# A change to a kernel

A Trainium2 kernel in raw Bass. Each change is traced through the code before it is run; then its result is given, and at the end why.

## The inputs

From the reference program:

~~~python
D_MODEL = 1024
BATCH = 1
SEQ = 256
DEPTH = 2
GRID_W = 64
CTX_LEN = 256
N_MOD = 9
D_FF = 2816
EPS = 1e-6
ROPE_BASE = 10000.0
RET_WIDTH = D_MODEL // 2
RET_HEADS = 4
RET_HEAD_DIM = RET_WIDTH // RET_HEADS
RET_CHUNK = 128
S5_WIDTH = D_MODEL - RET_WIDTH
S5_GROUP = 16
S5_GROUPS = S5_WIDTH // S5_GROUP
S5_STATE = 64
S5_DT_MIN = 0.001
S5_DT_MAX = 0.1
AB_IN_WIDTH = 4 * RET_WIDTH + S5_WIDTH
NA_HEADS = 16
NA_HEAD_DIM = D_MODEL // NA_HEADS
NA_KH_MAX = 8
NA_KW = 16
NA_QBLOCK_W = 16
NA_KSPAN_W = 2 * NA_KW
NEG_INF = -1e30
kernel_name = "hybrid_retention_s5_natten_macaron_dit"
~~~

The reference program's inputs, by name, type and shape:

~~~text
x: float32 [1, 256, 1024]
c: float32 [1, 1024]
ctx: float32 [1, 256, 1024]
c_ctx: float32 [1024]
w_mod: float32 [2, 1024, 9216]
b_mod: float32 [2, 9216]
norm_g: float32 [2, 3, 1024]
ffn_w1: float32 [2, 2, 1024, 5632]
ffn_w2: float32 [2, 2, 2816, 1024]
w_in_ab: float32 [1, 1024, 2560]
w_out_ab: float32 [1, 1024, 1024]
ret_decay_logit: float32 [1, 2, 4]
s5_lam_re: float32 [1, 2, 32, 64]
s5_lam_im: float32 [1, 2, 32, 64]
s5_log_dt: float32 [1, 2, 32]
s5_b_re: float32 [1, 2, 32, 64, 16]
s5_b_im: float32 [1, 2, 32, 64, 16]
s5_c_re: float32 [1, 2, 32, 16, 64]
s5_c_im: float32 [1, 2, 32, 16, 64]
s5_d: float32 [1, 512]
s5_glu_w: float32 [1, 512, 512]
s5_glu_b: float32 [1, 512]
na_w_qkv: float32 [1, 1024, 3072]
na_w_o: float32 [1, 1024, 1024]
na_rpb: float32 [1, 16, 15, 31]
final_g: float32 [1024]
~~~

## The kernel

This version passes the check below. Parts that the changes do not touch are left out, as marked.

~~~python
from contextlib import ExitStack
import numpy as np
import concourse.bass as bass
from concourse import mybir
F32 = mybir.dt.float32
F32R = mybir.dt.float32r
ALU = mybir.AluOpType
ACT = mybir.ActivationFunctionType
AX = mybir.AxisListType
P = 128
D = 1024
KT = D // P
NCTX = 256
NLAT = 256
T = NCTX + NLAT
HALVES = ((0, 0, NCTX), (1, NCTX, T))
FF = 2816
BLOCKS = (12, 10)
# ... lines 19 to 27 left out
SEGMENTS = (
# ... lines 29 to 33 left out
    + [(f"ffn3.{s}", n) for s, n in (("up0", 12), ("down0", 8), ("up1", 10), ("down1", 8))]
)
BASE, SIZE, ORDER = {}, {}, []
_n = 0
for _name, _count in SEGMENTS:
    BASE[_name], SIZE[_name] = _n, _count
    ORDER.append(_name)
    _n += _count
# ... lines 42 to 48 stand in the diff
    if _name in MOD_BESIDE:
        MOD_LOADS[_name] = tuple(_at)
        for _slot in range(MOD_BESIDE[_name][1]):
# ... lines 52 to 92 left out
def weight_tiles(x):
    tiles = np.zeros((TILES, P, 2048), np.float32)
# ... lines 95 to 103 left out
    w_in = column_tiles(x["w_in_ab"][0], 256)
# ... lines 105 to 109 left out
    for n, segment in enumerate(("na_q", "na_k", "na_v")):
# ... lines 111 to 114 left out
    out = {"tiles": weight_tiles(x)}
# ... lines 116 to 141 left out
    at = hd * RELH * RELW + (5 - p // GRID_W + r) * RELW - 48 + p % GRID_W + c
# ... lines 143 to 145 left out
def program(nc, i, out):
# ... lines 147 to 149 left out
    with ExitStack() as ctx:
        def sem(name):
            return ctx.enter_context(nc.semaphore(name))
        def sbuf(name, shape, dt=F32, scope=ctx):
            return scope.enter_context(nc.sbuf_tensor(name, shape, dt))
# ... lines 155 to 163 left out
        a_hi = sbuf("a_hi", [P, KT, T], F32R)
        a_lo = sbuf("a_lo", [P, KT, T], F32R)
        w_raw = sbuf("w_raw", [P, 2, 2048])
        w_hi = sbuf("w_hi", [P, 2, 2048], F32R)
        w_lo = sbuf("w_lo", [P, 2, 2048], F32R)
# ... lines 169 to 174 left out
        modv = sbuf("modv", [P, 2 * CHUNKS, 2])
        mod_acc = sbuf("mod_acc", [P, 2, 2, 2])
# ... lines 177 to 182 stand in the diff
        gate = sbuf("gate", [P, 2, KT])
        kint = sbuf("kint", [P, 32], mybir.dt.int32)
        sbuf("rows_gap", [P, 16])
        ps_all = ctx.enter_context(nc.psum_tensor("ps_all", [P, 4, 512], F32))
        ps = [ps_all[:, 2 * n:2 * n + 2] for n in range(2)]
        banks = ctx.enter_context(nc.psum_tensor("banks", [P, 4, 512], F32))
        bank = [banks[:, n] for n in range(4)]
        ps_sum = bank[3]
        glu_to = [[ps[0][:, 0, :], ps[0][:, 1, :]], [bank[2][:], bank[0][:]]]
        with ExitStack() as ffn:
            g_hi = sbuf("g_hi", [P, BLOCKS[0], T], F32R, ffn)
            g_lo = sbuf("g_lo", [P, BLOCKS[0], T], F32R, ffn)
            sil = sbuf("sil", [P, 2, T], F32, ffn)
            gated = sbuf("gated", [P, 2, T], F32, ffn)
# ... lines 197 to 202 stand in the diff
            cond_pad = sbuf("cond_pad", [P, KT, 32], F32, start)
        with ExitStack() as beside_up1:
# ... lines 205 to 208 left out
        with ExitStack() as end:
# ... lines 210 to 255 left out
        cond_ready = sem("cond_ready")
        w_in = [sem("w_in0"), sem("w_in1")]
        hi_ready, lo_ready, hi_half = sem("hi_ready"), sem("lo_ready"), sem("hi_half")
        pe_done = sem("pe_done")
        ps_free = [sem("ps_free0"), sem("ps_free1")]
# ... lines 261 to 267 left out
        sil_ready, g_split = sem("sil_ready"), sem("g_split")
# ... lines 269 to 275 left out
        g_hi_ready, normed_lat = sem("g_hi_ready"), sem("normed_lat")
        dve_chain = sem("dve_chain")
# ... lines 278 to 282 left out
        ret_sem = {n: sem("ret_" + n) for n in (
            "loads", "gam_in", "qk", "swapped", "by_cos", "rope", "gam", "exp1", "slope", "least", "cross", "exp2", "mask", "s", "p", "o",
            "osq", "kept", "gated", "sum", "std", "rstd", "spread", "mixed", "cast", "mix", "y_split", "ymix")}
        na_sem = {n: sem("na_" + n) for n in (
            "bias", "masked", "s", "added", "max", "exp", "recip", "scaled", "turned", "copied", "o",
            "hi", "mix")}
        out_stored = sem("out_stored")
        piece_in, piece_hi, piece_lo, piece_stored = sem("piece_in"), sem("piece_hi"), sem("piece_lo"), sem("piece_stored")
        parts_in = [sem("parts_in0"), sem("parts_in1")]
# ... lines 292 to 297 stand in the diff
        FFN_T0 = (0, 0, 0, NCTX)
        LAST_AT = slice(112, 112 + NLAT)
        FFN_AT = [slice(t0, T) for t0 in FFN_T0[:3]] + [LAST_AT]
        NORM_T0 = (0, 0, 0, 0, 0, NCTX, NCTX)
        AFTER_NORM = ("ffn0.up0", "s5_in", "ffn1.up0", "ffn2.up0", "na_k", "ffn3.up0")
        def split_halves(segment, n):
            return n - BASE["ffn3.up0"] - 1 if segment.startswith("ffn3") else None
        def width(segment):
            if "down" in segment:
                return BLOCKS[int(segment[-1])] * P
            return 4 * 256 if segment == "glu" else 2048
        def g_base(segment):
            return 22 * int(segment[3]) + (BLOCKS[0] if segment.endswith("1") else 0)
        def segment_of(n):
            for s in ORDER:
                if BASE[s] <= n < BASE[s] + SIZE[s]:
                    return s
            return None
# ... lines 316 to 320 left out
        PART_BASE = (0, 1, 3, 5, 7, 9, 10)
# ... lines 322 to 357 left out
        def early(value, n):
            return isinstance(value, int) and value < n
# ... lines 360 to 366 left out
        def piece_at(segment, it, slot):
            if segment == "ffn0.up0" and not early(it, 1) and not (isinstance(it, int) and it == 5):
                return 2 * it + slot - 2
            if segment == "ffn0.up1" and early(it, 2):
                return 2 * it + slot + 8
            return None
        piece_raw = scaled[:].rearrange("p s t -> p (s t)")
        piece_high = normed[:].rearrange("p s t -> p (s t)").bitcast(F32R)
# ... lines 375 to 380 stand in the diff
            return k - 2 if 2 <= k < 6 else None
        def turned_after(k):
# ... lines 383 to 385 left out
        def q_(name):
            return pt[:, STATE.index(name), :]
# ... lines 388 to 390 left out
        def mixer_loads(sp, segment, store_tables):
# ... lines 392 to 398 left out
            if segment == "ret_in":
                sp.wait_ge(pe_done, BASE["s5_in"])
# ... lines 401 to 405 left out
            if segment in BIAS_BESIDE:
                sp.wait_ge(pe_done, BASE["na_k"])
                n = 8 * BIAS_BESIDE.index(segment)
# ... lines 409 to 411 left out
        def _(sp):
            def fetch_mod(segment, it, slot):
                u = mod_at(segment, it, slot)
# ... lines 415 to 420 stand in the diff
            def fetch_weights(n, size, slot):
                if not early(n, 2):
                    sp.wait_ge(lo_ready, n - 1)
                src = i["tiles"][bass.ds(n, 1), :, 0:size].rearrange("a p c -> (a p) c")
                sp.dma_start(w_raw[:, slot, 0:size], src).then_inc(w_in[slot], 16)
# ... lines 426 to 435 left out
            def fetch_parts(j):
                sp.wait_ge(pe_done, BASE["ret_in"] + j - 1)
# ... lines 438 to 441 left out
            def retention_input():
                fetch_weights(BASE["ret_in"] + 1, 2048, 1)
                sp.wait_ge(piece_stored, 32 * PIECES)
                for j in range(2, 8):
                    fetch_parts(j)
                    if j <= 3:
                        sp.wait_ge(lo_ready, BASE["ret_in"] + j - 1)
                        sp.dma_start(w_raw[:, j - 2, 0:width("glu")], i["tiles"][BASE["glu"] + j - 2, :, 0:width("glu")]
                                     ).then_inc(w_in[j - 2], 16)
# ... lines 451 to 507 left out
            for segment in ORDER:
# ... lines 509 to 516 left out
                its = SIZE[segment] // 2
                body(segment, 0, its == 1)
                if segment == "ffn0.up0":
                    sp.wait_ge(mod_ready, FIRST_UNITS)
                if segment == "ffn0.down1":
# ... lines 522 to 528 stand in the diff
                    body(segment, 2, False)
                    body(segment, 3, False)
                    body(segment, 4, True)
                    continue
                if segment == "ffn0.down1":
# ... lines 534 to 556 left out
        def _(act):
            passed = [0]
            def split_hi(n, size, slot, count=1, half=None):
                act.wait_ge(w_in[slot], 8 * (n + 2 - slot) - passed[0])
                if not early(n, 2):
                    act.wait_ge(pe_done, n - 1)
                b = 0 if half is None else size // 2
                if half is not None:
                    nc.scalar.activation(w_hi[:, slot, 0:b], w_raw[:, slot, 0:b], ACT.Copy).then_inc(hi_half, 1)
                nc.scalar.activation(w_hi[:, slot, b:size], w_raw[:, slot, b:size], ACT.Copy).then_inc(hi_ready, count)
            def piece_to_high(p):
                if p is not None:
# ... lines 569 to 573 left out
                    nc.scalar.activation(piece_high, piece_raw, ACT.Copy).then_inc(piece_hi, 1)
            def angles(b):
                S = s5_sem
                if b == 0:
                    act.wait_ge(turn_ready, 1)
                    act.wait_ge(pe_done, BASE["ffn0.up1"])
# ... lines 580 to 587 left out
            def sines(b):
# ... lines 589 to 591 left out
                act.wait_ge(S["abs"], b + 1)
                nc.scalar.activation(early_sin[b % 2], early_sin[b % 2], ACT.Sin, scale=-TWO_PI)
                nc.scalar.activation(early_cos[b % 2], early_cos[b % 2], ACT.Sin, bias=half_pi[:, 0:1],
# ... lines 595 to 600 stand in the diff
                    act.wait_ge(pe_done, BASE[segment] + 2 * it + slot + 1)
                    nc.scalar.activation(sil[:, slot, t0:T], ps[slot][:, 0, t0:T], ACT.Silu).then_inc(sil_ready, 1)
                    act.wait_ge(ps_free[slot], BASE[segment] // 2 + it + 1)
                    g = g_hi[:, bass.ds(2 * it + slot, 1), FFN_AT[int(segment[3])]].rearrange("p a t -> p (a t)")
                    nc.scalar.activation(g, gated[:, slot, t0:T], ACT.Copy).then_inc(g_hi_ready, 1)
                def body(it, last):
                    for slot in range(2):
                        nxt = width(segment) if not (last and slot) else width(segment_of(BASE[segment] + SIZE[segment]))
# ... lines 609 to 617 left out
                if opens:
# ... lines 619 to 621 left out
                    if segment in ("ffn0.up0", "ffn1.up0"):
                        act.wait_ge(cond_in, 16 if segment == "ffn0.up0" else 32)
                        nc.scalar.activation(cond[:], cond[:], ACT.Silu).then_inc(cond_ready, 1)
                if segment == "ffn0.up0":
                    body(1, False)
                if segment == "ffn0.up1":
                    for it in range(SIZE[segment] // 2 - 1):
                        body(it, False)
                else:
# ... lines 631 to 636 stand in the diff
                if per == 1:
                    n = (BASE[last_h_tile(k_norm)] + k - slot) // 2
                else:
                    n = (BASE[last_h_tile(k_norm)] + k // 2) // 2
                act.wait_ge(ps_free[slot if per == 1 else (k // 2) % 2], n + 1)
                act.wait_ge(sq_summed, KT * k_norm + k - 1)
                nc.scalar.activation(sq[:, slot, t0:T], h[:, bass.ds(k, 1), t0:T].rearrange("p a t -> p (a t)"),
                                     ACT.Square).then_inc(sq_ready, 1)
            def down(segment):
                nxt = segment_of(BASE[segment] + SIZE[segment])
                k_norm = NORM_BESIDE.get(segment)
                tiles = SIZE[segment]
                def step(t, slot, first=False):
                    if segment == "ab_out" and t == 0:
# ... lines 651 to 658 stand in the diff
                        else:
                            for m in range(2):
                                square(k_norm, 2 * t - 2 + m, m)
                if segment == "ffn0.down0":
                    for t in range(tiles):
                        step(t, t % 2, t == 0)
                        if t % 2:
                            prepare(t // 2)
                elif segment == "ffn0.down1":
                    act.wait_ge(piece_stored, 32 * PIECES)
                    for t in range(tiles):
                        step(t, t % 2, t == 0)
                        if 1 <= t < 5:
# ... lines 672 to 677 stand in the diff
                    with act.Fori(1, tiles // 2 - 1) as it:
                        for slot in range(2):
                            step(2 * it + slot, slot)
                    step(tiles - 2, 0)
                    step(tiles - 1, 1)
                else:
                    for t in range(tiles):
                        step(t, t % 2, t == 0)
            def halved_norm(k_norm):
                n = BASE[AFTER_NORM[k_norm]]
                last = range(norm_first(k_norm), KT)
                def square_half(k, half):
# ... lines 690 to 693 left out
                    else:
                        act.wait_ge(ps_free[1], n // 2)
# ... lines 696 to 712 left out
                act.wait_ge(w_in[1], 8 * (n + 2) - passed[0])
# ... lines 714 to 817 left out
            def mixer0():
                S, R = s5_sem, ret_sem
                base = BASE["ret_in"]
# ... lines 821 to 1010 left out
        def _(dve):
            chain = [0]
            def link(ins):
                chain[0] += 1
                ins.then_inc(dve_chain, 1)
                dve.wait_ge(dve_chain, chain[0])
            def split_lo(n, size, slot, count=1, half=None):
                b = 0 if half is None else size // 2
                if half is not None:
                    dve.wait_ge(hi_half, half)
                    nc.vector.tensor_tensor(w_lo[:, slot, 0:b], w_raw[:, slot, 0:b],
                                            w_hi[:, slot, 0:b].bitcast(F32), ALU.subtract)
                dve.wait_ge(hi_ready, n + 1)
                nc.vector.tensor_tensor(w_lo[:, slot, b:size], w_raw[:, slot, b:size],
                                        w_hi[:, slot, b:size].bitcast(F32), ALU.subtract).then_inc(lo_ready, count)
            def piece_to_low(p):
                if p is not None:
# ... lines 1028 to 1030 left out
                    nc.vector.tensor_tensor(piece_low, piece_raw, piece_high.bitcast(F32), ALU.subtract).then_inc(piece_lo, 1)
            def mod_unit(u, raw, junk, acc, between=None):
# ... lines 1033 to 1043 left out
                nc.vector.tensor_tensor(modv[:, at, :], mod_acc[:, acc],
                                        bias_mod[:, at].rearrange("p (m a) -> p m a", a=1).broadcast_to([P, 2, 2]),
                                        ALU.add).then_inc(mod_ready, 1)
# ... lines 1047 to 1052 left out
                dve.wait_ge(mod_in[slot], 16 * (MOD_LOADS[segment][slot] + it + 1 - begin))
                mod_unit(u, mod_raw[:, slot], mod_junk, slot, between)
            def fraction(b):
# ... lines 1056 to 1062 stand in the diff
                    dve.wait_ge(sil_ready, g_base(segment) + 2 * it + slot + 1)
                    nc.vector.tensor_tensor(gated[:, slot, t0:T], sil[:, slot, t0:T], ps[slot][:, 1, t0:T],
                                            ALU.mult).then_inc(ps_free[slot], 1)
                def low(j, slot):
                    dve.wait_ge(g_hi_ready, g_base(segment) + j + 1)
                    hi, lo = [x[:, bass.ds(j, 1), FFN_AT[int(segment[3])]].rearrange("p a t -> p (a t)") for x in (g_hi, g_lo)]
                    nc.vector.tensor_tensor(lo, gated[:, slot, t0:T], hi.bitcast(F32), ALU.subtract).then_inc(g_split, 1)
                def body(it, last):
                    for slot in range(2):
                        nxt = width(segment) if not (last and slot) else width(segment_of(BASE[segment] + SIZE[segment]))
# ... lines 1073 to 1089 left out
                if segment in ("ffn0.up0", "ffn1.up0"):
                    dve.wait_ge(cond_ready, 2 if segment == "ffn0.up0" else 3)
# ... lines 1092 to 1101 left out
            def residual(n, slot, at, pair, t0, gated_by=gate):
                dve.wait_ge(pe_done, n + 1)
                for m in range(pair):
                    for half, b, e in halves(t0):
                        ins = nc.vector.scalar_tensor_tensor(
# ... lines 1107 to 1109 left out
                ins.then_inc(ps_free[slot], 1)
            def down(segment):
                f, b = int(segment[3]), int(segment[-1])
                if b == 0:
                    dve.wait_ge(mod_ready, (col(NORM_OF[f], 2) + KT) // 2)
                    for v in range(2):
                        ins = nc.vector.tensor_scalar(gate[:, v, :], modv[:, col(NORM_OF[f], 2):col(NORM_OF[f], 2) + KT, v],
                                                      0.5, None, ALU.mult)
                    link(ins)
                nxt = segment_of(BASE[segment] + SIZE[segment])
                def body(it, last):
                    for slot in range(2):
                        n = BASE[segment] + 2 * it + slot
# ... lines 1123 to 1131 stand in the diff
                            t = 2 * it + slot
                            if 2 <= t < 6:
                                finished(t - 2)
                            if 1 <= t < 5:
                                least(t - 1)
                            if t in (0, 1, 3, 5):
# ... lines 1138 to 1144 stand in the diff
                    with dve.Fori(0, SIZE[segment] // 2 - 1) as it:
                        body(it, False)
                body(SIZE[segment] // 2 - 1, True)
            def halved_norm(k_norm):
                n = BASE[AFTER_NORM[k_norm]]
                g = (k_norm // 3) * 24 + (k_norm % 3) * KT
                def residual_half(half):
                    b, e = HALVES[half][1:]
                    for k in range(norm_first(k_norm), KT):
                        ins = nc.vector.scalar_tensor_tensor(
                            h[:, k, b:e], closing_to(k_norm, k - norm_first(k_norm), half), gate[:, half, k:k + 1],
                            h[:, k, b:e], ALU.mult, ALU.add)
                    ins.then_inc(h_half if half == 0 else ps_free[1], 1)
                def root_mean_half(half):
# ... lines 1159 to 1163 left out
                    nc.vector.tensor_reduce(total[:, 2 * half:2 * half + 2], parts[:, 2 * half:2 * half + 2], AX.X,
                                            ALU.add).then_inc(total_ready, 1)
                    dve.wait_ge(std_ready, PART_BASE[k_norm] + half + 1)
                    nc.vector.reciprocal(rstd[:, 2 * half:2 * half + 2], std[:, 2 * half:2 * half + 2]).then_inc(rstd_ready, 1)
                def scale(k, half):
# ... lines 1169 to 1171 left out
                    nc.vector.scalar_tensor_tensor(ahead[k % 4][:, b:e], h[:, k, b:e], gain[:, half, k:k + 1],
                                                   bank[half][:, b:e], ALU.mult, ALU.mult).then_inc(scaled_ready, 1)
                def low(k, half):
                    b, e = HALVES[half][1:]
                    dve.wait_ge(a_hi_ready, made(k_norm, k, half))
                    nc.vector.scalar_tensor_tensor(a_lo[:, k, b:e], ahead[k % 4][:, b:e],
                                                   modv[:, col(k_norm, 0) + k, half:half + 1],
                                                   a_hi[:, k, b:e].bitcast(F32), ALU.add, ALU.subtract).then_inc(a_ready, 1)
# ... lines 1180 to 1182 left out
                for v in range(2):
                    ins = nc.vector.scalar_tensor_tensor(gain[:, v, :], modv[:, col(k_norm, 1):col(k_norm, 1) + KT, v], 1.0,
# ... lines 1185 to 1213 left out
            def norm(k_norm):
# ... lines 1215 to 1220 left out
                for v in range(2):
                    ins = nc.vector.scalar_tensor_tensor(gain[:, v, :], modv[:, col(k_norm, 1):col(k_norm, 1) + KT, v], 1.0,
# ... lines 1223 to 1226 left out
                def scale(k):
                    if k >= 4:
                        dve.wait_ge(a_ready, KT * PART_BASE[k_norm] + k - 3)
                    for half, b, e in halves(t0):
                        ins = nc.vector.scalar_tensor_tensor(ahead[k % 4][:, b:e], h[:, k, b:e], gain[:, half, k:k + 1],
# ... lines 1232 to 1323 left out
            def finished(hd):
# ... lines 1325 to 1329 left out
                for t in range(2):
                    at = d[:, 0, 384 * t:384 * t + P]
                    ins = nc.vector.tensor_tensor(at, at, const[:, C_IDENT:C_IDENT + P], ALU.add)
                ins.then_inc(R["mask"], 1)
            def prepare(tile):
                S = s5_sem
                mul, add, sub = ALU.mult, ALU.add, ALU.subtract
# ... lines 1337 to 1446 left out
            def mixer0():
                S, R = s5_sem, ret_sem
                mul, add, sub = ALU.mult, ALU.add, ALU.subtract
                base = BASE["ret_in"]
# ... lines 1451 to 1465 left out
                part = [prod[:, 256 * n:256 * n + 256] for n in range(4)]
                def w_products(b, n0, n1):
# ... lines 1468 to 1470 left out
                    for n in range(n0, n1):
                        x, z = BY_PART[n]
                        ins = nc.vector.tensor_tensor(
# ... lines 1474 to 1478 left out
                def w_combine(b, g):
# ... lines 1480 to 1485 left out
                    ins = nc.vector.tensor_tensor(wb[at, :, 0, :, 16 * g:16 * g + 16], o[0], o[1], sub)
                    if g == 1:
                        ins.then_inc(S["w"], 1)
                def c_products(b, n0, n1):
# ... lines 1490 to 1493 left out
                    for n in range(n0, n1):
                        x, z = BY_PART[n]
                        ins = nc.vector.tensor_tensor(
# ... lines 1497 to 1501 left out
                def c_combine(b, g):
# ... lines 1503 to 1507 left out
                    for ri, op in ((0, add), (1, sub)):
                        o = [part[2 * ri + n][at].rearrange("p (q n k) -> p q n k", q=2, n=8) for n in range(2)]
                        ins = nc.vector.tensor_tensor(cp[at, b % 2, :, ri, 1:9, 16 * g:16 * g + 16], o[0], o[1], op)
                    if g == 1:
                        ins.then_inc(S["c"], 1)
                def pair_of_states(pair):
                    b, slot = pair // 2, pair % 2
                    products, combine = (c_products, c_combine) if slot else (w_products, w_combine)
# ... lines 1516 to 1545 left out
                    for ri, op in ((0, sub), (1, add)):
                        ins = nc.vector.tensor_tensor(xs[:, slot, :, ri, 1:P + 1], back[:, 0, :, ri, :], back[:, 1, :, ri, :], op)
# ... lines 1548 to 1584 left out
                    nc.vector.tensor_tensor(heads[:, hd, :], heads[:, hd, :], gs[:, hd, :], mul).then_inc(R["gated"], 1)
# ... lines 1586 to 1599 left out
                for m in range(4):
                    ins = nc.vector.tensor_tensor(a_lo[:, 4 + m, :], y[:, m, :], a_hi[:, 4 + m, :].bitcast(F32), sub)
# ... lines 1602 to 1627 left out
            def pair_down(segment, k_norm, t0):
                nxt = segment_of(BASE[segment] + SIZE[segment])
# ... lines 1630 to 1642 left out
            def mixer1():
# ... lines 1644 to 1672 left out
                def low(tile):
                    dve.wait_ge(N["hi"], tile + 1)
                    nc.vector.tensor_tensor(
                        a_lo[:, tile, LAST_AT].rearrange("p (r c) -> p r c", c=GRID_W),
                        bank[tile % 2][:, 0:NLAT].rearrange("p (r c) -> p r c", c=GRID_W)[:, :, ::-1],
                        a_hi[:, tile, LAST_AT].bitcast(F32).rearrange("p (r c) -> p r c", c=GRID_W),
                        ALU.subtract).then_inc(N["mix"], 1)
# ... lines 1680 to 1712 left out
        def _(pool):
            def add_squares(k_norm):
                t0 = NORM_T0[k_norm]
                pool.wait_ge(sq_summed, KT * k_norm)
                for k in range(1, KT - 2):
# ... lines 1718 to 1720 left out
                    nc.gpsimd.tensor_tensor(sq_acc[:, t0:T], sq[:, 0, t0:T] if k == 1 else sq_acc[:, t0:T],
                                            sq[:, k % 2, t0:T], ALU.add).then_inc(sq_summed, 2 if k == 1 else 1)
            def mixer0():
# ... lines 1724 to 1728 left out
                pool.wait_ge(pe_done, BASE["s5_in"])
# ... lines 1730 to 1732 left out
                for b in range(8):
# ... lines 1734 to 1738 left out
                    for g in range(2):
                        at = slice(64 * g, 64 * g + 64)
                        ins = nc.gpsimd.tensor_tensor(wb[at, :, 1, :, 16 * g:16 * g + 16], o[0][at], o[1][at], ALU.add)
                    ins.then_inc(S["w_im"], 1)
                    pool.wait_ge(S["w_im"], b + 1)
                    if b < 4:
                        for n in (2 * b, 2 * b + 1):
                            pool.wait_ge(ret_sem["swapped"], n + 1)
                            nc.gpsimd.tensor_tensor(qk[:, n, NCTX:T], qk[:, n, NCTX:T], const[:, C_COS:C_COS + NLAT],
# ... lines 1748 to 1753 stand in the diff
            for f in range(4):
                if f == 1:
                    mixer0()
                if f == 3:
# ... lines 1758 to 1763 stand in the diff
            def turn(dst, src, n=P):
                return pe.transpose(dst, src, const[0:n, C_IDENT:C_IDENT + n])
            def three(dst, w, x, start, stop_, before_lo=None):
                pe.matmul(dst, w[1], x[0], start=start, stop=False)
                pe.matmul(dst, w[0], x[0], start=False, stop=False)
# ... lines 1769 to 1775 stand in the diff
                        pe.wait_ge(lo_ready, BASE[segment] + 2 * it + slot + 1)
                        pe.wait_ge(ps_free[slot], BASE[segment] // 2 + it)
                        w = [x[:, slot].rearrange("p (k h f) -> p k h f", k=KT, h=2) for x in (w_hi, w_lo)]
                        for k in range(KT):
                            for m in range(2):
                                mm = three(ps[slot][:, m, t0:T], [x[:, k, m] for x in w],
                                           (a_hi[:, k, FFN_AT[int(segment[3])]], a_lo[:, k, FFN_AT[int(segment[3])]]),
                                           k == 0, k == KT - 1)
                        mm.then_inc(pe_done, 1)
# ... lines 1785 to 1791 left out
            def down(segment):
                f, b = int(segment[3]), int(segment[-1])
                t0, K = FFN_T0[f], BLOCKS[b]
                g_end = g_base(segment) + K
                def tile(it, slot):
                    pe.wait_ge(lo_ready, BASE[segment] + 2 * it + slot + 1)
                    pe.wait_ge(ps_free[slot], BASE[segment] // 2 + it)
# ... lines 1799 to 1805 stand in the diff
                    mm.then_inc(pe_done, 1)
                its = SIZE[segment] // 2
                with pe.Fori(0, its - 1 if closing(segment) else its) as it:
# ... lines 1809 to 1815 left out
            def close(k_norm, K, pair, weights, rows):
                n = BASE[AFTER_NORM[k_norm]] - 1
                first = norm_first(k_norm)
                def part(ks, half):
# ... lines 1820 to 1824 left out
                pe.wait_ge(lo_ready, n + 1)
                pe.wait_ge(ps_free[1], n // 2)
                part(range(K), 0).then_inc(half_done, 1)
# ... lines 1828 to 1859 left out
            def halved_opening(k_norm):
                n = BASE[AFTER_NORM[k_norm]]
                def unit(slot, k, b, e, half):
# ... lines 1863 to 1865 left out
                    for m in range(2):
                        lo = (lambda: pe.wait_ge(a_ready, made(k_norm, k, half))) if slot == 0 and m == 0 else None
# ... lines 1868 to 1972 left out
            def opening(k_norm):
# ... lines 1974 to 1977 left out
                for slot, k in order:
# ... lines 1979 to 1985 left out
                    for m in range(2):
                        lo = (lambda: pe.wait_ge(a_ready, KT * PART_BASE[k_norm] + k + 1)) if slot == 0 and m == 0 else None
# ... lines 1988 to 2314 left out
~~~

## The check

Each version is built for the chip and then run in the instruction-level simulator with its race detector on. The run must end, and the outputs must be finite and agree with the reference within bounds. A version can fail by a data race, a semaphore race, a deadlock, NaN or inf, wrong values, a read of memory that it has not written, or a refusal by the build. The simulator fills memory that was never written with NaN and refuses most reads of bytes that still belong to an earlier tile.

## Change 1, to the kernel above

~~~diff
--- before.py
+++ after.py
@@ -42,7 +42,10 @@
 TILES = _n
 MOD_BESIDE = {"ffn0.up0": (8, 2, 1, 5), "ffn0.down0": (18, 1, 0, 4), "ffn0.up1": (22, 2, 0, 5),
               "ffn1.up0": (32, 2, 1, 5), "ffn1.down0": (42, 1, 0, 4), "ffn1.up1": (46, 2, 0, 5),
-              "ffn2.up0": (56, 2, 1, 5), "ffn2.down0": (66, 1, 0, 4), "ffn2.up1": (70, 2, 0, 1)}
+              "ffn1.down1": (56, 1, 0, 2), "ffn2.up0": (58, 2, 1, 5), "ffn2.down1": (68, 1, 0, 4)}
+SEVEN = ("ffn2.up1",)
+BEFORE_SEVEN = ("ffn2.down0",)
+AFTER_SEVEN = ("ffn2.down1",)
 MOD_LOADS = {}
 _at = [0, 0]
 for _name in ORDER:
@@ -177,6 +180,8 @@
         gain = sbuf("gain", [P, 2, KT])
         sq = sbuf("sq", [P, 2, T])
         sq_acc = sbuf("sq_acc", [P, T])
+        with ExitStack() as beside_stat:
+            last_token_lo = sbuf("last_token_lo", [P, 4, NCTX], F32R, beside_stat)
         stat = sbuf("stat", [P, 2 * 2 * 2 * (P + 1)])
         scaled = sbuf("scaled", [P, 2, T])
         normed = sbuf("normed", [P, 2, T])
@@ -197,6 +202,8 @@
             with ExitStack() as mod:
                 mod_raw = sbuf("mod_raw", [P, 2, 2, D], F32, mod)
                 mod_junk = sbuf("mod_junk", [P, 2, D], mybir.dt.bfloat16, mod)
+            with ExitStack() as seven:
+                token_sums = sbuf("token_sums", [P, 5, 4, NCTX], F32R, seven)
         with ExitStack() as start:
             start_w = sbuf("start_w", [P, KT, KT, 2 * P], F32, start)
             start_row = sbuf("start_row", [P, 2, 2 * P], F32, start)
@@ -292,6 +299,15 @@
         mask_kept = [sem(f"mask_kept{n}") for n in range(4)]
         mask_in = [sem(f"mask_in{n}") for n in range(4)]
         turn_ready = sem("turn_ready")
+        op_hi, OP_HI_AT = start_even, KT // 2
+        op_lo, OP_LO_AT = start_product, KT
+        op_sum, OP_SUM_AT = start_gain, KT
+        op_done, OP_DONE_AT = start_turned, KT
+        token_raw, TOKEN_RAW_AT = start_copied, KT
+        token_hi, TOKEN_HI_AT = start_hi, 4
+        token_lo, TOKEN_LO_AT = start_lo, 5
+        op_gated, OP_GATED_AT = normed_lat, KT
+        op_copied, OP_COPIED_AT = cond_ready, 3
         table_kept = [sem("table_kept0"), sem("table_kept1")]
         table_in = [sem("table_in0"), sem("table_in1")]
         NORM_OF = (0, 2, 3, 5)
@@ -375,6 +391,36 @@
         piece_low = sq[:].rearrange("p s t -> p (s t)").bitcast(F32R)
         score_bank = [banks[:, 2:4, :], ps_all[:, 0:2, :]]
         PAIRS = UNITS // 2
+        REGION = (0, 1, 3, 2, 4, 6, 5)
+        SUM_OF = {2: 0, 3: 1, 4: 2, 6: 3}
+        w_sums = [scaled[:, 0], scaled[:, 1], normed[:, 0], normed[:, 1]]
+        outs = sq[:].rearrange("p s t -> p (s t)")
+        below, above = slice(0, 4), slice(4, 8)
+        ctx_at, lat_at = slice(0, NCTX), slice(NCTX, T)
+        rows_of = [(a_hi[:, below, ctx_at], a_lo[:, below, ctx_at]), (a_hi[:, above, ctx_at], a_lo[:, above, ctx_at]),
+                   (token_sums[:, 0], token_sums[:, 1]), (token_sums[:, 2], token_sums[:, 3]), (token_sums[:, 4], last_token_lo[:]),
+                   (a_hi[:, below, lat_at], a_lo[:, below, lat_at]), (a_hi[:, above, lat_at], a_lo[:, above, lat_at])]
+        TOKEN_SUMS = (2, 3, 4, 5)
+        def ring(w, j, i):
+            r = (7 * j + i + 1) % 8
+            return w[:].rearrange("p s c -> p (s c)")[:, 512 * r:512 * r + 512].rearrange("p (k f) -> p k f", k=4)
+        def block_of(slot, output, part):
+            return w_raw[:, slot].rearrange("p (a k h f) -> p a k h f", a=2, k=4, h=2)[:, part, :, output]
+        def operand(j, i):
+            if i in SUM_OF:
+                return w_sums[SUM_OF[i]].rearrange("p (k f) -> p k f", k=4)
+            return block_of(j % 2, *{0: (0, 0), 1: (0, 1), 5: (1, 1)}[i])
+        def products(slot):
+            return (ps_all if slot == 0 else banks)[:].rearrange("p a t -> p (a t)")
+        def region(slot, r, n=1):
+            return products(slot)[:, 256 * r:256 * (r + n)]
+        def wait_product(engine, segment, j, i):
+            if i == 6:
+                engine.wait_ge(pe_done, BASE[segment] + j + 1)
+            else:
+                engine.wait_ge(op_done, OP_DONE_AT + 60 * SEVEN.index(segment) + 6 * j + i + 1)
+        def raw_tokens(x):
+            return x[:].rearrange("p s t -> p (s t)").rearrange("p (k t) -> p k t", k=4)
         def pair_of(j):
             return j // 2, j % 2, 2 * (j % 2)
         def beside_first(k):
@@ -415,6 +461,8 @@
                 if u is None:
                     return
                 per, begin = MOD_BESIDE[segment][1:3]
+                if segment in AFTER_SEVEN and early(it, 1):
+                    sp.wait_ge(pe_done, BASE[segment])
                 sp.wait_ge(mod_ready, u if per == 1 or early(it, begin + 1) else u - 1)
                 src = i["w_mod"][bass.ds(u, 1)].rearrange("a p c -> (a p) c")
                 sp.dma_start(mod_raw[:, slot].rearrange("p a c -> p (a c)"), src).then_inc(mod_in[slot], 16)
@@ -522,7 +570,7 @@
                     sp.wait_ge(mod_ready, 32)
                     sp.dma_start(b_raw[:].rearrange("p n c k -> p (n c k)"), i["s5_b"]).then_inc(s5_sem["loads"], 16)
                     sp.dma_start(c_in[:].rearrange("p n c k -> p (n c k)"), i["s5_c"]).then_inc(s5_sem["loads"], 16)
-                peeled = segment in ("ffn0.up0", "ffn0.up1")
+                peeled = segment in ("ffn0.up0", "ffn0.up1", "ffn1.down1")
                 if peeled:
                     body(segment, 1, False)
                 if segment == "ffn0.up1":
@@ -595,6 +643,9 @@
                                      scale=-TWO_PI).then_inc(S["tables"], 1)
                 nc.scalar.activation(warm[:], eps[:], ACT.Silu)
             def up(segment):
+                if segment in SEVEN:
+                    seven_up(segment)
+                    return
                 t0 = FFN_T0[int(segment[3])]
                 opens = segment in AFTER_NORM
                 def finish(it, slot):
@@ -631,6 +682,57 @@
                     with act.Fori(2 if segment == "ffn0.up0" else 1 if opens else 0, SIZE[segment] // 2 - 1) as it:
                         body(it, False)
                 body(SIZE[segment] // 2 - 1, True)
+            def operand_hi(segment, j, i):
+                n = BASE[segment] + j
+                if i in SUM_OF:
+                    act.wait_ge(op_sum, OP_SUM_AT + 40 * SEVEN.index(segment) + 4 * j + SUM_OF[i] + 1)
+                elif i == 0:
+                    act.wait_ge(w_in[j % 2], 8 * (n + 2 - j % 2) - passed[0])
+                if 7 * j + i >= 8:
+                    wait_product(act, segment, *divmod(7 * j + i - 8, 7))
+                else:
+                    act.wait_ge(pe_done, BASE[segment] - (1 if (i + 1) % 8 < 4 and j == 0 or i == 0 else 0))
+                nc.scalar.activation(ring(w_hi, j, i), operand(j, i), ACT.Copy).then_inc(hi_ready if i == 6 else op_hi, 1)
+            def seven_up(segment):
+                for i in range(3, 7):
+                    operand_hi(segment, 0, i)
+                tiles = SIZE[segment]
+                def silu(j):
+                    act.wait_ge(ps_free[j % 2], (BASE[segment] + j) // 2 + 1)
+                    nc.scalar.activation(sil[:, j % 2, :], outs[:, 0:T], ACT.Silu).then_inc(sil_ready, 1)
+                def first_product(j):
+                    wait_product(act, segment, j, 0)
+                    if j >= 2:
+                        act.wait_ge(g_split, g_base(segment) + j - 1)
+                    nc.scalar.activation(gated[:, j % 2, 256:512], region(j % 2, 0), ACT.Copy).then_inc(op_copied, 1)
+                def gated_hi(j):
+                    act.wait_ge(op_gated, OP_GATED_AT + tiles * SEVEN.index(segment) + j + 1)
+                    nc.scalar.activation(g_hi[:, j, :], gated[:, j % 2, :], ACT.Copy).then_inc(g_hi_ready, 1)
+                for j in range(tiles):
+                    if j < tiles - 1:
+                        operand_hi(segment, j + 1, 0)
+                    if j:
+                        silu(j - 1)
+                    if j < tiles - 1:
+                        operand_hi(segment, j + 1, 1)
+                        operand_hi(segment, j + 1, 2)
+                    first_product(j)
+                    if j:
+                        gated_hi(j - 1)
+                    if j < tiles - 1:
+                        for i in range(3, 7):
+                            operand_hi(segment, j + 1, i)
+                    else:
+                        wait_product(act, segment, j, 2)
+                        split_hi(BASE[segment] + tiles, width(segment_of(BASE[segment] + tiles)), 0)
+                silu(tiles - 1)
+                gated_hi(tiles - 1)
+            def token_high(segment, t):
+                if segment in BEFORE_SEVEN and t in (2, 4, 5, 7):
+                    n = (2, 4, 5, 7).index(t)
+                    act.wait_ge(token_raw, TOKEN_RAW_AT + 4 * BEFORE_SEVEN.index(segment) + n + 1)
+                    nc.scalar.activation(rows_of[TOKEN_SUMS[n]][0], raw_tokens((sq, sil, gated, sil)[n]),
+                                         ACT.Copy).then_inc(token_hi, 1)
             def square(k_norm, k, slot):
                 t0 = NORM_T0[k_norm]
                 per = 1 if "down" in last_h_tile(k_norm) else 2
@@ -651,8 +753,12 @@
                         pass
                     elif not (isinstance(t, int) and t == tiles - 1):
                         split_hi(BASE[segment] + t + 1, width(segment), 1 - slot, half=split_halves(segment, BASE[segment] + t + 1))
+                    elif nxt in SEVEN:
+                        for i in range(3):
+                            operand_hi(nxt, 0, i)
                     elif nxt:
                         split_hi(BASE[segment] + t + 1, width(nxt), 0, half=split_halves(segment, BASE[segment] + t + 1))
+                    token_high(segment, t)
                     if k_norm and not first:
                         if "down" in segment:
                             square(k_norm, t - 1, 1 - slot)
@@ -672,6 +778,9 @@
                             exponentials(t - 1)
                         if t < 4:
                             slopes(t)
+                elif segment in BEFORE_SEVEN:
+                    for t in range(tiles):
+                        step(t, t % 2, t == 0)
                 elif "down" in segment:
                     step(0, 0, True)
                     step(1, 1)
@@ -1056,7 +1165,106 @@
                 dve.wait_ge(s5_sem["magic"], b + 1)
                 nc.vector.scalar_tensor_tensor(early_sin[b % 2], early_cos[b % 2], MAGIC, early_sin[b % 2], ALU.subtract,
                                                ALU.subtract).then_inc(s5_sem["frac"], 1)
+            def operand_lo(segment, j, i):
+                if i == 6:
+                    dve.wait_ge(hi_ready, BASE[segment] + j + 1)
+                else:
+                    dve.wait_ge(op_hi, OP_HI_AT + 60 * SEVEN.index(segment) + 6 * j + i + 1)
+                nc.vector.tensor_tensor(ring(w_lo, j, i), operand(j, i), ring(w_hi, j, i).bitcast(F32),
+                                        ALU.subtract).then_inc(lo_ready if i == 6 else op_lo, 1)
+            def seven_up(segment):
+                for i in range(3, 7):
+                    operand_lo(segment, 0, i)
+                tiles = SIZE[segment]
+                def two(x):
+                    return x.rearrange("p (a t) -> p a t", a=2)
+                def early_sums(j):
+                    slot = j % 2
+                    u2 = gated[:, slot, 0:256]
+                    p1 = gated[:, slot, 256:512]
+                    dve.wait_ge(op_copied, OP_COPIED_AT + tiles * SEVEN.index(segment) + j + 1)
+                    wait_product(dve, segment, j, 4)
+                    nc.vector.tensor_tensor(u2, p1, region(slot, 4), ALU.add).then_inc(dve_chain, 1)
+                    chain[0] += 1
+                    nc.vector.tensor_tensor(outs[:, 0:256], p1, region(slot, 1), ALU.add)
+                    dve.wait_ge(dve_chain, chain[0])
+                    link(nc.vector.tensor_tensor(two(outs[:, 256:768]), two(region(slot, 2, 2)),
+                                                 u2.rearrange("p (a t) -> p a t", a=1).broadcast_to([P, 2, 256]), ALU.add))
+                    link(nc.vector.tensor_tensor(outs[:, 768:1024], outs[:, 512:768], region(slot, 2), ALU.add))
+                def last_sums(j):
+                    slot = j % 2
+                    wait_product(dve, segment, j, 6)
+                    nc.vector.tensor_tensor(outs[:, 256:768], outs[:, 256:768], region(slot, 5, 2),
+                                            ALU.add).then_inc(ps_free[slot], 1)
+                def gating(j):
+                    dve.wait_ge(sil_ready, g_base(segment) + j + 1)
+                    nc.vector.tensor_tensor(gated[:, j % 2, :], sil[:, j % 2, :], outs[:, T:2 * T], ALU.mult).then_inc(op_gated, 1)
+                def low(j):
+                    dve.wait_ge(g_hi_ready, g_base(segment) + j + 1)
+                    nc.vector.tensor_tensor(g_lo[:, j, :], gated[:, j % 2, :], g_hi[:, j, :].bitcast(F32),
+                                            ALU.subtract).then_inc(g_split, 1)
+                for j in range(tiles):
+                    if j:
+                        last_sums(j - 1)
+                    if j < tiles - 1:
+                        operand_lo(segment, j + 1, 0)
+                    if j:
+                        gating(j - 1)
+                    if j < tiles - 1:
+                        operand_lo(segment, j + 1, 1)
+                        operand_lo(segment, j + 1, 2)
+                    if j:
+                        low(j - 1)
+                    if j < tiles - 1:
+                        operand_lo(segment, j + 1, 3)
+                        operand_lo(segment, j + 1, 4)
+                    early_sums(j)
+                    if j < tiles - 1:
+                        operand_lo(segment, j + 1, 5)
+                        operand_lo(segment, j + 1, 6)
+                    else:
+                        split_lo(BASE[segment] + tiles, width(segment_of(BASE[segment] + tiles)), 0)
+                last_sums(tiles - 1)
+                gating(tiles - 1)
+                low(tiles - 1)
+            def token_parts(segment, t):
+                b11, b21, b22 = rows_of[0], rows_of[1], rows_of[6]
+                b12 = (a_hi[:, below, lat_at], a_lo[:, below, lat_at])
+                base = 4 * BEFORE_SEVEN.index(segment)
+                t3, t1, t2, other = raw_tokens(sq), raw_tokens(sil), raw_tokens(gated), raw_tokens(gated)
+                def combined(o, a, b, op):
+                    return nc.vector.tensor_tensor(o, a, b, op)
+                def token_low(n, raw):
+                    dve.wait_ge(token_hi, TOKEN_HI_AT + base + n + 1)
+                    hi, lo = rows_of[TOKEN_SUMS[n]]
+                    nc.vector.tensor_tensor(lo, raw, hi.bitcast(F32), ALU.subtract).then_inc(token_lo, 1)
+                if t == 0:
+                    combined(t3, b22[0].bitcast(F32), b12[0].bitcast(F32), ALU.subtract)
+                    link(combined(other, b22[1].bitcast(F32), b12[1].bitcast(F32), ALU.subtract))
+                if t == 1:
+                    combined(t3, t3, other, ALU.add).then_inc(token_raw, 1)
+                if t == 2:
+                    token_low(0, t3)
+                    combined(t1, b12[0].bitcast(F32), b11[0].bitcast(F32), ALU.subtract)
+                    link(combined(other, b12[1].bitcast(F32), b11[1].bitcast(F32), ALU.subtract))
+                if t == 3:
+                    combined(t1, t1, other, ALU.add).then_inc(token_raw, 1)
+                    dve.wait_ge(token_raw, TOKEN_RAW_AT + base + 2)
+                    link(combined(t2, b22[0].bitcast(F32), t1, ALU.subtract))
+                if t == 4:
+                    token_low(1, t1)
+                    combined(t2, t2, b22[1].bitcast(F32), ALU.add).then_inc(token_raw, 1)
+                if t == 5:
+                    token_low(2, t2)
+                    link(combined(t1, b21[0].bitcast(F32), t2, ALU.subtract))
+                if t == 6:
+                    combined(t1, t1, b21[1].bitcast(F32), ALU.add).then_inc(token_raw, 1)
+                if t == 7:
+                    token_low(3, t1)
             def up(segment):
+                if segment in SEVEN:
+                    seven_up(segment)
+                    return
                 t0 = FFN_T0[int(segment[3])]
                 opens = segment in AFTER_NORM
                 def gating(it, slot):
@@ -1123,9 +1331,14 @@
                         def between():
                             if not (last and slot):
                                 split_lo(n + 1, width(segment), 1 - slot, half=split_halves(segment, n + 1))
+                            elif nxt in SEVEN:
+                                for i in range(3):
+                                    operand_lo(nxt, 0, i)
                             elif nxt:
                                 split_lo(n + 1, width(nxt), 1 - slot, half=split_halves(segment, n + 1))
                         mod_beside(segment, it, slot, between)
+                        if segment in BEFORE_SEVEN:
+                            token_parts(segment, 2 * it + slot)
                         if segment == "ffn0.down0" and slot:
                             prepare(it)
                         if segment == "ffn0.down1":
@@ -1138,7 +1351,7 @@
                                 prepare({0: 4, 1: 5, 3: 6, 5: 7}[t])
                         if not (last and slot and closing(segment)):
                             residual(n, slot, 2 * it + slot, 1, FFN_T0[f])
-                if segment in ("ffn0.down0", "ffn0.down1"):
+                if segment in ("ffn0.down0", "ffn0.down1", "ffn1.down1") + BEFORE_SEVEN:
                     for it in range(SIZE[segment] // 2 - 1):
                         body(it, False)
                 else:
@@ -1748,6 +1961,24 @@
                                                     ALU.mult).then_inc(ret_sem["by_cos"], 1)
             def mixer1():
                 add_squares(4)
+            def weight_sums(segment):
+                at = SEVEN.index(segment)
+                for j in range(SIZE[segment]):
+                    n, slot = BASE[segment] + j, j % 2
+                    pool.wait_ge(w_in[slot], 8 * (n + 2 - slot) - 48)
+                    a11, a12, a21, a22 = [block_of(slot, o, a) for o in range(2) for a in range(2)]
+                    s3, s1, s2, s4 = [w_sums[x].rearrange("p (k f) -> p k f", k=4) for x in range(4)]
+                    for x, (o, a, b, op) in enumerate(((s3, a11, a21, ALU.subtract), (s1, a21, a22, ALU.add),
+                                                       (s2, s1, a11, ALU.subtract), (s4, a12, s2, ALU.subtract))):
+                        if j == 0 and x == 0:
+                            pool.wait_ge(pe_done, BASE[segment] - 2)
+                        if j and x < 3:
+                            pool.wait_ge(op_lo, OP_LO_AT + 60 * at + 6 * (j - 1) + x + 3)
+                        elif j:
+                            pool.wait_ge(lo_ready, n)
+                        if x >= 2:
+                            pool.wait_ge(op_sum, OP_SUM_AT + 40 * at + 4 * j + x)
+                        nc.gpsimd.tensor_tensor(o, a, b, op).then_inc(op_sum, 1)
             nc.gpsimd.memset(cond_pad[:].rearrange("p k c -> p (k c)"), 0.0).then_inc(set_done, 1)
             nc.gpsimd.memset(half_pi[:], float(np.pi / 2)).then_inc(set_done, 1)
             nc.gpsimd.memset(magic[:], MAGIC).then_inc(set_done, 1)
@@ -1758,6 +1989,8 @@
                     mixer1()
                 if f:
                     add_squares(NORM_OF[f])
+                if f"ffn{f}.up1" in SEVEN:
+                    weight_sums(f"ffn{f}.up1")
             add_squares(6)
         @block.tensor
         def _(pe):
@@ -1769,7 +2002,29 @@
                 if before_lo:
                     before_lo()
                 return pe.matmul(dst, w[0], x[1], start=False, stop=stop_)
+            def seven_up(segment):
+                at = SEVEN.index(segment)
+                for j in range(SIZE[segment]):
+                    n, slot = BASE[segment] + j, j % 2
+                    pe.wait_ge(ps_free[slot], n // 2)
+                    for i in range(7):
+                        if j == 0 and i == 4:
+                            pe.wait_ge(ps_free[1], n // 2)
+                        if j == 0 and i in TOKEN_SUMS:
+                            pe.wait_ge(token_lo, TOKEN_LO_AT + 4 * at + i - 1)
+                        if i == 6:
+                            pe.wait_ge(lo_ready, n + 1)
+                        else:
+                            pe.wait_ge(op_lo, OP_LO_AT + 60 * at + 6 * j + i + 1)
+                        hi, lo = ring(w_hi, j, i), ring(w_lo, j, i)
+                        for k in range(4):
+                            mm = three(region(slot, REGION[i]), (hi[:, k], lo[:, k]), [x[:, k] for x in rows_of[i]],
+                                       k == 0, k == 3)
+                        mm.then_inc(pe_done if i == 6 else op_done, 1)
             def up(segment):
+                if segment in SEVEN:
+                    seven_up(segment)
+                    return
                 t0 = FFN_T0[int(segment[3])]
                 def body(it):
                     for slot in range(2):
@@ -1799,7 +2054,9 @@
                     pe.wait_ge(g_split, g_end - 2)
                     w = [x[:, slot, 0:K * P].rearrange("p (k f) -> p k f", k=K) for x in (w_hi, w_lo)]
                     for k in range(K):
-                        if k == K - 2:
+                        if k == K - 2 and segment in AFTER_SEVEN:
+                            pe.wait_ge(g_split, g_end - 1)
+                        elif k == (K - 1 if segment in AFTER_SEVEN else K - 2):
                             pe.wait_ge(g_split, g_end)
                         mm = three(ps[slot][:, 0, t0:T], [x[:, k] for x in w],
                                    (g_hi[:, k, FFN_AT[f]], g_lo[:, k, FFN_AT[f]]), k == 0, k == K - 1)
~~~

### Trace

1. Hunks in order.
- MOD tables: units 56-57 move to ffn1.down1, 58-67 to ffn2.up0, 68-71 to ffn2.down1; ffn2.up1 becomes the seven-product segment.
- SBUF: `last_token_lo` is opened and closed before `stat`; `token_sums` takes the place of `mod_raw` and `mod_junk`.
- Semaphores: old ones renamed with offsets.
- Helpers: ring of eight 512-column weight chunks, seven PSUM regions of 256 columns, row operands.
- SP: a pe_done wait before the first ffn2.down1 mod load; ffn1.down1 peeled.
- ACT: `operand_hi`, `seven_up`, `token_high`. DVE: `operand_lo`, `seven_up`, `token_parts`.
- Pool: `weight_sums`. PE: `seven_up`, and finer g_split waits in down1.

2. Is the algebra right? s3=a11-a21, s1=a21+a22, s2=s1-a11, s4=a12-s2. Tokens: t3=b22-b12, t1=b12-b11, t2=b22-t1, and the fourth is b21-t2. Regions: 0=a11·b11, 1=a12·b21, 2=s1·t1, 3=s3·t3, 4=s2·t2, 5=s4·b22, 6=a22·(b21-t2). `early_sums` gives C11=r0+r1, u2=r0+r4, u2+r2, u2+r3, and C22=u2+r3+r2. `last_sums` adds r5 to u2+r2 (C12) and r6 to u2+r3 (C21). These are Winograd's formulas with the fourth token sum negated, so its product is added. `outs[:, 0:T]` is output 0 over all tokens. Correct.

3. Overlays. `last_token_lo` is 4·256·4=4096 B and `stat` 8·129·4=4128 B, so it stays inside `stat`. `token_sums` is 20480 B; `mod_raw` 16384 plus `mod_junk` 4096 is 20480. The next load over it waits `sp.wait_ge(pe_done, BASE[segment])` for ffn2.down1, after every product. Could that wait deadlock? Tile 9's operands are all made during trip 8 and its bank set is freed by `last_sums(7)`, so PE finishes tile 9 without the down1 weights. No cycle.

4. Mod counts: 46+10=56, 56+2=58, 58+10=68, 68+4=72. The ffn3 gate, columns 136-143, needs 72 units and gets them in ffn2.down1. How `mod_at` treats a register trip of ffn1.down1 beyond count 2 is in left-out lines.

5. Ring. (0,0..2) use chunks 1-3, in slot 0, and wait pe_done BASE-1; (0,3..6) use 4-7 and wait BASE; (1,0) uses chunk 0 and waits BASE-1. Later operands wait for product 7j+i-8, the chunk's previous user. At the end the 1280 columns of the next weights use chunks 0 to 2; tile 9's products 0-2 use them, and `wait_product(act, segment, j, 2)` covers them. Closed.

6. Pool. For j>0, x=0,1,2 wait for the lows of i=2,3,4 of j-1, and x=3 waits `lo_ready, n`, the low of i=6. s2 and s4 wait op_sum 4j+2 and 4j+3 for their inputs. Pool has no PSUM operand. `fetch_weights` overwrites a raw slot only after `lo_ready, n - 1`, which follows the block's last reader. The literal 48 must equal ACT's `passed[0]`, which is set in left-out lines.

7. Token sums. t=0,1 make t3 in sq; ACT rounds it at t=2. t1 in sil becomes raw at t=3, is rounded at t=4; t2 in gated becomes raw at t=4, is rounded at t=5; the last in sil becomes raw at t=6, is rounded at t=7 onto b12's place. b12 is last read at t=2. Each raw buffer is rewritten after `token_low`, which waited for ACT. PE waits token_lo 1..4 for i=2..5. Closed.

8. Trips of `seven_up` for deadlock. DVE `low(j-1)` needs `gated_hi(j-1)`, behind `first_product(j)`, which needs only product (j,0) and `low(j-2)`. DVE `operand_lo(j+1,4)` needs product (j,3); `early_sums(j)` needs (j,4); ACT's i=5 and i=6 need (j,4) and (j,5). PE's operands for j come from trip j-1. Progress holds. `outs` is rewritten in `early_sums(j)` after `gating(j-1)`, which waited sil_ready; `gating` reads `last_sums` through ps_free and sil_ready. No SBUF race there. op_copied starts at 3, as the printed cond_ready waits imply; the other offsets depend on left-out lines.

9. PSUM reuse between tiles. Slot 0 takes all of ps_all; i=4 at j=0 also waits ps_free[1]. Down1 slot 1 waits for tile 9's `last_sums`, which follows tile 8's reads. Closed.

10. PSUM banks inside a tile. A bank holds 512 fp32, so regions 0,1 share bank 0, regions 2,3 bank 1, regions 4,5 bank 2. The Trainium skill's PSUM page says that two engines in one bank and quadrant at once collide even at disjoint columns. Does ACT read region 0 while PE writes region 1? For j<9, `operand_hi(segment, j + 1, 2)` comes first on ACT and waits for product 7(j+1)+2-8=7j+1, which is (j,1). So bank 0 is quiet. Closed for those trips.

11. For j=9 both `if j < tiles - 1:` blocks before `first_product` are skipped. ACT does `silu(8)` and then `wait_product(act, segment, j, 0)`. PE's product (9,1) needs op_lo (9,1), already made in trip 8, so PE goes straight from region 0 to region 1 of the same bank. The read `region(j % 2, 0)` is released exactly as PE starts twelve matmuls into that bank. The wait on product 2 stands after the read. Nothing orders the pair.

12. Region 4 and region 5. DVE waits `wait_product(dve, segment, j, 4)` and reads region 4 in bank 2. PE then does product 5 (region 6, bank 3) and product 6 (region 5, bank 2). Product 6 waits `lo_ready, n + 1`, signalled in trip j-1, before DVE's `early_sums(j)`. So DVE's read and PE's write into bank 2 are unordered on every tile, with only product 5's duration between them. `last_sums` waits product 6, so regions 5 and 6 are safe.

13. Weighing. The algebra, overlays, ring and counts close. The riskiest access is ACT's region-0 read in tile 9, against PE's write to the other half of the bank; the region-4 read is a second unordered pair in every tile. Bytes never overlap, so a byte-only detector would see nothing; the check counts bank conflicts as data races, which makes this the likeliest first failure. The left-out mod and offset lines are a smaller doubt.

Verdict before the run: it fails with a data race (chance of passing: 43 in 100).

### Result

The version failed with a data race.

~~~text
PsumBankConflict: PSUM bank conflict (core 0): DVE READ(ps_all) and the earlier PE WRITE(ps_all) both use PSUM bank 2, partitions 0-31, and nothing orders them: the earlier instruction is PE instruction #5719 and engine DVE is only synchronized with PE instructions through #5700.
Prior Instruction I-10750 :  PE Matmult out=[dt.float32@ps_all_set+1280:[[2048, 128], [1, 256]]] in=[dt.float32r@a_hi_set+3328:[[4096, 128], [1, 256]], dt.float32r@w_lo_set+3840:[[4096, 128], [1, 128]]] start_tensor_calc=False stop_tensor_calc=False tile_size=(128, 128) tile_position=(0, 0) 
Current Instruction I-5890 : DVE TensorTensor wait:S[start_turned]>=13 out=[dt.float32@gated_set:[[1024, 128], [1, 256]]] in=[dt.float32@gated_set+256:[[1024, 128], [1, 256]], dt.float32@ps_all_set+1024:[[2048, 128], [1, 256]]] op=AluOpType.add  update:S[dve_chain]++1
~~~

## Why change 1 failed

Another version passed the same check. Against the failing version:

~~~diff
--- before.py
+++ after.py
@@ -391,7 +391,7 @@
         piece_low = sq[:].rearrange("p s t -> p (s t)").bitcast(F32R)
         score_bank = [banks[:, 2:4, :], ps_all[:, 0:2, :]]
         PAIRS = UNITS // 2
-        REGION = (0, 1, 3, 2, 4, 6, 5)
+        REGION = (0, 1, 3, 2, 4, 7, 6)
         SUM_OF = {2: 0, 3: 1, 4: 2, 6: 3}
         w_sums = [scaled[:, 0], scaled[:, 1], normed[:, 0], normed[:, 1]]
         outs = sq[:].rearrange("p s t -> p (s t)")
@@ -701,7 +701,7 @@
                     act.wait_ge(ps_free[j % 2], (BASE[segment] + j) // 2 + 1)
                     nc.scalar.activation(sil[:, j % 2, :], outs[:, 0:T], ACT.Silu).then_inc(sil_ready, 1)
                 def first_product(j):
-                    wait_product(act, segment, j, 0)
+                    wait_product(act, segment, j, 1)
                     if j >= 2:
                         act.wait_ge(g_split, g_base(segment) + j - 1)
                     nc.scalar.activation(gated[:, j % 2, 256:512], region(j % 2, 0), ACT.Copy).then_inc(op_copied, 1)
@@ -1194,7 +1194,7 @@
                 def last_sums(j):
                     slot = j % 2
                     wait_product(dve, segment, j, 6)
-                    nc.vector.tensor_tensor(outs[:, 256:768], outs[:, 256:768], region(slot, 5, 2),
+                    nc.vector.tensor_tensor(outs[:, 256:768], outs[:, 256:768], region(slot, 6, 2),
                                             ALU.add).then_inc(ps_free[slot], 1)
                 def gating(j):
                     dve.wait_ge(sil_ready, g_base(segment) + j + 1)
~~~

The message names DVE's read of region 4 in tile 0: `start_turned` ≥ 13 is 8 + 4 + 1, so product i=4 is done. The read at offset 1024 lies in bank 2. The PE write at offset 1280 is region 5, the other half of that bank. `w_lo_set+3840` is ring chunk 7 (3584) plus 256, so i=6, k=2. DVE is ordered only through #5700, the end of product 4. Product 5 takes twelve matmuls, and the seventh of product 6 is #5719.

The cause is `REGION = (0, 1, 3, 2, 4, 6, 5)` with `wait_product(dve, segment, j, 4)`. Product 6 waits for `lo_ready` and earlier-tile frees, not for this read.

The repair gives products 5 and 6 regions 7 and 6, both in bank 3, and `last_sums` reads `region(slot, 6, 2)`. Region 4 then has bank 2 alone, which cures the race. The wait on product 1 cures the separate ACT read beside region 1.

The deciding rule is on the PSUM skill page, and the message applies it: two engines may not use one bank and quadrant at once, even at disjoint columns. The page reports error 1004 and wrong read data on chip when they overlap, so an overlapping run would be harmed; a chip run is not run here.

The trace in hindsight. Step 12 decided it: it names DVE's region-4 read against product 6's write to region 5, which is the reported pair. Step 12's "signalled in trip j-1" is false for tile 0, where `operand_lo(segment, 0, 6)` stands before the loop. Step 8's "PE's operands for j come from trip j-1" is false for tile 0 in the same way; neither slip changes its step's conclusion. Step 13's "likeliest first failure" is false: it put ACT's region-0 read in tile 9 first, but the region-4 pair is met in tile 0. The result settles that the checker judges two engines' accesses in one PSUM bank and quadrant by bank, not bytes. The tile 9 ACT pair is not named by the message; the passing version removes it by waiting for product 1. Steps 4, 6 and 8 rested partly on left-out lines for `mod_at`, `passed[0]` and the semaphore offsets.

To carry over. When a change packs several separately signalled products into half-bank PSUM regions, check that an engine reading one half has waited for, or holds back, the matmuls writing the other half of that 2 KiB bank.
